# A change to a kernel

A Trainium2 kernel in raw Bass. Each change is traced through the code before it is run; then its result is given, and at the end why.

## The inputs

From the reference program:

~~~python
D_MODEL = 1024
BATCH = 1
SEQ = 512
DEPTH = 2
CHUNK = 64
N_A = DEPTH // 2
N_B = DEPTH - N_A
CONV_WIDTH = 3
N_HEADS = 16
HEAD_DIM = D_MODEL // N_HEADS
D_FF = -(-8 * D_MODEL // (3 * 256)) * 256
Q_BLOCK = 128
N_MOD = 6
LN_EPS = 1e-5
DEEPNORM_ALPHA = (2.0 * DEPTH) ** 0.25
DEEPNORM_BETA = (8.0 * DEPTH) ** -0.25
DEPTH_2 = 1
MLA_HEADS = 4
QK_NOPE = 128
QK_ROPE = 64
V_HEAD = 128
Q_LORA = 256
KV_LORA = 256
QK_HEAD = QK_NOPE + QK_ROPE
MLA_WIDTH = MLA_HEADS * V_HEAD
HG_HEADS = 4
HG_DK = 128
HG_DV = 128
HG_FDIM = HG_HEADS * HG_DK
HG_WIDTH = HG_HEADS * HG_DV
D_MIX = MLA_WIDTH + HG_WIDTH
D_FF_2 = -(-8 * D_MODEL // (3 * 256)) * 256
PLE_DIM = 256
ROPE_THETA = 10000.0
EPS = 1e-6
IN_SIZES = (Q_LORA, KV_LORA, QK_ROPE, HG_FDIM, HG_FDIM, HG_FDIM, HG_WIDTH, HG_WIDTH)
D_IN = sum(IN_SIZES)
IN_SPLITS = tuple(int(v) for v in np.cumsum(IN_SIZES)[:-1])
_drawn_inputs = setup_inputs
def setup_inputs(seed=0):
    out = dict(first_inputs(seed))
    for name, value in second_inputs(seed + 1).items():
        if name != "x":
            out[name + "_2"] = value
    return out
def setup_inputs(seed=0):
    import zlib
    import numpy as np
    out = dict(_drawn_inputs(seed))
    spreads = {}
    factors = {'b_ada': 3.555,
     'b_ada_kv': 8.0,
     'w_k': 3.313,
     'w_f': 8.0,
     'b_f': 4.729,
     'attn_w_q': 3.316,
     'g_qa_2': 8.0,
     'g_kva_2': 8.0,
     'g_qn_2': 8.0,
     'g_kn_2': 8.0,
     'lb_param_2': 64.0,
     'g_ple_2': 200.0,
     'g_hgo_2': 8.0,
     'g_ffn_2': 7.414,
     'p_2': 3.195,
     'w_ple_gate_2': 4.554,
     'w_ple_proj_2': 3.2}
    for name, (base, spread) in spreads.items():
        noise = np.random.default_rng([zlib.crc32(name.encode()), seed]).standard_normal(out[name].shape)
        drawn = base * np.exp(spread * noise) if base else spread * noise
        out[name] = __import__('jax').numpy.asarray(drawn.astype(out[name].dtype))
    for name, factor in factors.items():
        out[name] = (out[name] * factor).astype(out[name].dtype)
    return out
~~~

## The kernel

This version passes the check below. Parts that the changes do not touch are left out, as marked.

~~~python
from contextlib import ExitStack
from itertools import zip_longest
import numpy as np
import concourse.bass as bass
from concourse import mybir
F32 = mybir.dt.float32
F32R = mybir.dt.float32r
I32 = mybir.dt.int32
ALU = mybir.AluOpType
ACT = mybir.ActivationFunctionType
P = 128
S = 512
D = 1024
DT = D // P
# ... lines 15 to 28 left out
FIRST_STEPS = 8
C_IDENT, C_ONES, C_MEAN, C_MASK, C_TRIF, C_TRIB, C_ROT, C_RESET, C_FREQ, C_HALF = 0, 128, 256, 384, 512, 576, 640, 768, 1280, 1281
C_COLS = 1283
PAIR_COLS = 4 * P
def constant_table():
# ... lines 34 to 36 left out
    t[:, C_MEAN:C_MEAN + P] = 1 / D
# ... lines 38 to 51 left out
    half, pair = P // 2, np.zeros((P, PAIR_COLS), np.float32)
    for n in range(2):
        rows = slice(n * half, (n + 1) * half)
# ... lines 55 to 59 left out
    def __init__(self, sem, by=1):
        self.sem, self.by, self.n = sem, by, 0
class Marks:
    def __init__(self):
        self.signals, self.table, self.counting = [], {}, True
    def counter(self, sem, by=1):
        self.signals.append(Signal(sem, by))
        return self.signals[-1]
    def mark(self, signal, *event):
        signal.n += signal.by
        if self.counting:
            self.table[event] = (signal, signal.n)
        return signal.sem, signal.by
# ... lines 73 to 76 left out
    def due(self, seen, *events):
        if self.counting:
            return []
        need = {}
        for event in events:
            if event is not None:
                s, n = self.table[event]
                if n > max(seen.get(s, 0), need.get(s, 0)):
                    need[s] = n
        seen.update(need)
        return [(s.sem, n) for s, n in need.items()]
# ... lines 88 to 94 left out
    return home[:, start * S:start * S + n * width].rearrange("p (n w) -> p n w", n=n)
def wide(ap):
    return ap.unsqueeze(2).to_broadcast((P, NCH, CHUNK))
def chunks(ap):
    return ap.rearrange("p (n c) -> p n c", n=NCH)
def program(nc, t, out):
    with ExitStack() as ctx:
# ... lines 102 to 108 stand in the diff
        keys_landed = [signal(f"keys_landed{i}", 16) for i in range(2)]
        forget_landed = [signal(f"forget_landed{i}", 16) for i in range(2)]
        out_stored = signal("out_stored", 16)
        w_landed = [signal(f"w_landed{i}", 16) for i in range(3)]
        mod_landed = [signal(f"mod_landed{i}", 16) for i in range(2)]
        first_landed = [signal(f"first_landed{i}", 16) for i in range(FIRST_STEPS)]
        bank_full, turned_full, sums_full = signal("bank_full"), signal("turned_full"), signal("sums_full")
        scores_full, values_full = signal("scores_full"), signal("values_full")
        hi_cut, act_moved, act_curve = signal("hi_cut"), signal("act_moved"), signal("act_curve")
        act_operand, act_state = signal("act_operand"), signal("act_state")
        lo_cut, dve_bank, dve_stream = signal("lo_cut"), signal("dve_bank"), signal("dve_stream")
        dve_small, dve_operand, dve_mods = signal("dve_small"), signal("dve_operand"), signal("dve_mods")
        dve_state, dve_probs = signal("dve_state"), signal("dve_probs")
        pool_operand, pool_stream, pool_state = signal("pool_operand"), signal("pool_stream"), signal("pool_state")
# ... lines 123 to 137 left out
        X = tiles(x_home, DT)
        oh, off = at("operand_hi", DT * S, F32R)
        ol = at("operand_lo", DT * S, F32R)[0]
        H_hi, H_lo = tiles(oh, DT), tiles(ol, DT)
# ... lines 142 to 156 left out
        vecs = at("vectors", 256, F32)[0]
        mods = at("modulations", 14 * DT, F32)[0]
# ... lines 159 to 164 left out
        B = [ctx.enter_context(nc.psum_tensor(f"bank{i}", [P, S], F32)) for i in range(8)]
        ident, ones, mean_w = (cst[:, c:c + P] for c in (C_IDENT, C_ONES, C_MEAN))
# ... lines 167 to 191 left out
        def vcol(name, i=0, n=1, rows=P):
            c = COLUMN[name] + i
            return vecs[0:rows, c:c + n]
        SEGS = [("w_ada", 0, i) for i in range(6)] + [("w_ada", 1, 0), ("w_ada", 1, 1), ("w_ada_kv", 0, 0),
                ("w_ada_kv", 0, 1)] + [("w_ada", 1, i) for i in (2, 3, 4, 5)]
        STEPS = 4 * len(SEGS)
        first_slot = m_raw + [v for v in (a_home[:, 0:4 * S], a_home[:, 4 * S:8 * S], a_home[:, 8 * S:12 * S],
                                          a_home[:, 12 * S:16 * S], g_home[:, 8 * S:12 * S], g_home[:, 12 * S:16 * S])]
        mod_slot = lambda g: first_slot[g] if g < FIRST_STEPS else m_raw[g % 2]
        def mod_of(*seg):
            n = SEGS.index(seg)
            return mods[:, n * DT:(n + 1) * DT], ("mods", n)
# ... lines 204 to 222 left out
        for j in range(DT // 2):
            for part, name in ((1, "conv_c"), (2, "conv_v"), (0, "conv_b")):
                put_full(name, t["conv_w_in"][0], [part * D + j * COL])
        put_full("conv_out", t["conv_w_out"][0], span(0, D))
        put_ffn("ffn0", t["ffn_w_gate"][0], t["ffn_w_up"][0], t["ffn_w_down"][0])
        put_full("fox_q", t["attn_w_q"][0], span(0, D))
        for c0 in span(0, D):
            put_full("fox_k", t["w_k"], [c0])
            put_full("fox_v", t["w_v"], [c0])
        put_full("fox_o", t["attn_w_o"][0], span(0, D))
# ... lines 233 to 256 left out
        put_full("mix_o", t["w_o_2"][0], span(0, D))
        put_ffn("ffn2", t["w_gate_2"][0], t["w_up_2"][0], t["w_down_2"][0])
        put_plain("ple_proj", t["w_ple_proj_2"][0], 0, 2, 0, 1024)
        put_full("ple_gate", t["w_ple_gate_2"][0], span(0, D))
# ... lines 261 to 292 left out
        mod_c = cols[:, 30 * DT:31 * DT]
        RR, R = slice(0, ROPE), slice(0, FOX_HEADS)
        cw = lambda j, d: vcol("conv_w", j * DT + d)
        xn = view(g_home, 0, TT, D)
# ... lines 297 to 307 left out
        v_nat = [g_home[:, n * S:n * S + D] for n in (8, 10, 20, 22)]
# ... lines 309 to 368 left out
        rk_of = lambda h: X[6 + h % 2]
# ... lines 370 to 383 left out
        class Scan:
# ... lines 385 to 394 left out
            def before(self, h):
# ... lines 396 to 400 left out
        forward = Scan(0, X[0:6], B[6], B[7], 0)
        backward = [Scan(1, home, B[6 * (1 - h % 2)], B[6 * (1 - h % 2) + 1], 1 + h % 3)
                    for h, home in enumerate((X[0:6], A[0:6], A[6:12], X[0:6]))]
# ... lines 404 to 445 left out
        o_nat = view(g_home, 4, TT, D)
        def sync_program(e):
# ... lines 448 to 458 left out
            def load_mod(g):
                if g >= STEPS or g < loaded["mod"]:
                    return
                loaded["mod"] += 1
                name, layer, i = SEGS[g // 4]
                q = g % 4
                src = t[name][layer] if name == "w_ada" else t[name]
                src = src.rearrange("(p k) n -> p k n", k=DT)[:, 2 * q:2 * q + 2, i * GS:(i + 1) * GS]
                if g >= FIRST_STEPS:
                    for s in due(seen, ("mod_used", g - 2 if g >= FIRST_STEPS + 2 else g - FIRST_STEPS)):
                        e.wait_ge(*s)
                e.dma_start(mod_slot(g).rearrange("p (k n) -> p k n", k=2), src).then_inc(
                    *mark(first_landed[g] if g < FIRST_STEPS else mod_landed[g % 2], "mod", g))
            def load_forget(p):
                for s in due(seen, ("forget_stored",), ("fox_max", p - 2, 2) if p >= 2 else ("mods", len(SEGS) - 1)):
                    e.wait_ge(*s)
                for hh in range(2):
                    e.dma_start(fox_fb(p, hh), forget_sums[2 * p + hh:2 * p + hh + 1, :].to_broadcast((P, S))).then_inc(
                        *mark(forget_landed[p % 2], "forget", p))
            def load_keys(pair):
                for s in due(seen, ("keys_stored",), ("spilled",), ("mla_max", TT - 1) if pair else None):
                    e.wait_ge(*s)
# ... lines 481 to 493 stand in the diff
            for i in range(N):
                if i == where["z_cq"][0]:
                    for s in due(seen, ("rms_low", 0, DT - 1)):
                        e.wait_ge(*s)
                    e.dma_start(pos_i, t["positions_2"].to_broadcast((P, S))).then_inc(*mark(pos_landed, "pos"))
                    for s in due(seen, ("x_normed", DT - 1), ("rms_full", 0, DT - 1), ("rms_sq", 0, DT - 1)):
                        e.wait_ge(*s)
# ... lines 501 to 519 left out
                load_mod(FIRST_STEPS + i + 1)
# ... lines 521 to 529 left out
                        load_forget(p)
            for i in range(TT):
                for s in due(seen, ("o", i, 0), ("o", i, 1)):
                    e.wait_ge(*s)
                e.dma_start(out[0, i * P:(i + 1) * P, :], o_nat[:, i, :]).then_inc(*mark(out_stored, "out"))
            for s in due(seen, ("out",)):
                e.wait_ge(*s)
# ... lines 537 to 543 stand in the diff
                ins.then_inc(*mark(sums_full, "mod_sum", seg))
            def take(i):
                g = FIRST_STEPS + i
                if g % 4 == 0 and 2 <= g // 4 - 1 < len(SEGS):
                    mod_sum(g // 4 - 1)
            def product(i, hi, lo, hi_of, lo_of, start=True, stop=True, order=None, before=()):
                _, kt, n, _ = plan[i]
                wh, wl, pos = w_tile(i, False), w_tile(i, True), place_of[i]
                order = list(order or range(kt))
                for k in order:
                    for b in range(n // P):
                        bank, c = bank_at(pos + b)[:, :], slice(b * P, (b + 1) * P)
                        first, last = start and k == order[0], k == order[-1]
                        for s in due(seen, ("hi", i), hi_of(k), emptied(pos + b) if first else None,
                                     *(before if first else ())):
                            e.wait_ge(*s)
                        e.matmul(bank, wh[:, k, c], hi[k], start=first, stop=False)
                        for s in due(seen, ("lo", i)):
                            e.wait_ge(*s)
                        e.matmul(bank, wl[:, k, c], hi[k], start=False, stop=False)
                        for s in due(seen, lo_of(k)):
                            e.wait_ge(*s)
                        ins = e.matmul(bank, wh[:, k, c], lo[k], start=False, stop=stop and last)
                        if last and stop:
                            ins.then_inc(*mark(bank_full, "full", pos + b))
                        elif last and b == n // P - 1:
                            ins.then_inc(*mark(bank_full, "half", i))
                if stop:
                    marks.table[("used", i)] = marks.table[("full", pos + n // P - 1)]
                else:
                    marks.table[("used", i)] = marks.table[("half", i)]
            def product_tokens(i, hi_of, lo_of):
                wh, wl, pos = w_tile(i, False), w_tile(i, True), place_of[i]
                for ti in range(TT):
                    bank, c = bank_at(pos + ti)[:, 0:COL], slice(ti * P, (ti + 1) * P)
                    for s in due(seen, ("hi", i), ("lo", i), emptied(pos + ti)):
                        e.wait_ge(*s)
                    for k in range(DT):
                        for s in due(seen, hi_of(k), lo_of(k)):
                            e.wait_ge(*s)
                        e.matmul(bank, H_hi[k][:, c], wh[:, k, :], start=k == 0, stop=False)
                        e.matmul(bank, H_hi[k][:, c], wl[:, k, :], start=False, stop=False)
                        ins = e.matmul(bank, H_lo[k][:, c], wh[:, k, :], start=False, stop=k == DT - 1)
# ... lines 587 to 602 left out
            def ln_sums(n):
                parts = ((x_total, x_squares, ("total", n, 5), ("sq_added", n, 5)),
                         (X[6], sq_ring[1], ("shifted", n, 6), ("sq", n, 6)), (X[7], sq_ring[0], ("shifted", n, 7), ("sq", n, 7)))
                for i, (x, x2, x_ready, x2_ready) in enumerate(parts):
                    last = i == 2
                    for s in due(seen, x_ready, (("vecs",), ("centred", 0, DT - 1), ("fox_o_lo", FOX_PAIRS - 1), ("centred", 2, DT - 1))[n]):
# ... lines 609 to 618 left out
            def residual(name, parts, hi, lo, hi_of, lo_of, n_ln=None, order=None):
                for c, i in enumerate(where[name]):
# ... lines 621 to 624 left out
                    product(i, hi[k0:], lo[k0:], lambda k: hi_of(k0 + k), lambda k: lo_of(k0 + k), h == 0, h == parts - 1, order)
                    if c == 2 * parts - 1 and n_ln is not None:
                        ln_mean(n_ln)
            def ffn(name, n_ln, hi_of, lo_of):
                for part in range(2):
                    for j, g, u in ffn_chunks(name, part)[0]:
                        take(g)
                        product(g, H_hi, H_lo, hi_of, lo_of)
                        take(u)
                        product(u, H_hi, H_lo, hi_of, lo_of)
                    residual(f"{name}_down{part}", 2, G_hi, G_lo, lambda f: ("ghi", name, FFN_PARTS[part][0] + f),
                             lambda f: ("glo", name, FFN_PARTS[part][0] + f), n_ln if part == 1 else None)
            for s in due(seen, ("small",), ("cleared",)):
                e.wait_ge(*s)
# ... lines 639 to 658 stand in the diff
            ln_sums(1)
            for i in where["fox_q"]:
                take(i)
                product(i, H_hi, H_lo, lambda k: ("h", "ln", 1, k), lambda k: ("hlo", "ln", 1, k))
            h_kv, l_kv = (lambda k: ("h", "kv", k)), (lambda k: ("hlo", "kv", k))
            for k in range(DT):
                wh, wl = (w[:, k * P:(k + 1) * P] for w in (fgate_hi, fgate_lo))
                for s in due(seen, ("fgate",), h_kv(k), ("centred", 1, DT - 1)):
                    e.wait_ge(*s)
                e.matmul(B[6][:, :], wh, H_hi[k], start=k == 0, stop=False)
                e.matmul(B[6][:, :], wl, H_hi[k], start=False, stop=False)
                for s in due(seen, l_kv(k)):
                    e.wait_ge(*s)
                ins = e.matmul(B[6][:, :], wh, H_lo[k], start=False, stop=k == DT - 1)
            ins.then_inc(*mark(sums_full, "forget_in"))
            take(where["fox_k"][0])
            product(where["fox_k"][0], H_hi, H_lo, h_kv, l_kv)
# ... lines 676 to 678 left out
            def fox_scores(p, x):
                start = 0
                for i in FOX_TILES[x]:
                    n = (i + 1) * P
                    for hh in range(2):
                        r = slice(FOX_DIM * hh, FOX_DIM * hh + FOX_DIM)
# ... lines 685 to 690 left out
                for i in FOX_TILES[x]:
                    n = (i + 1) * P
                    for half in range(2):
                        for hh in range(2):
                            r = slice(FOX_DIM * hh, FOX_DIM * hh + FOX_DIM)
# ... lines 696 to 701 left out
            def fox_turn(p, x):
                last = (p, x - 1) if x else (p - 1, 2)
                before = [("fox_pt", *last, hh) for hh in range(2)] if p or x else [("normed", 1, DT - 1)]
                for hh in range(2):
                    bank, c = (turn_bank[0], 2 * P * hh) if x == 2 else (turn_bank[hh], 0)
                    for i in FOX_TILES[x]:
                        for j in range(i + 1):
                            for s in due(seen, ("prob", p, hh, i), *before):
                                e.wait_ge(*s)
                            ins = e.transpose(bank[:, c:c + P], fox_probs(hh, i)[:, j * P:(j + 1) * P], ident)
                            c += P
                    ins.then_inc(*mark(turned_full, "fox_turned", p, x, hh))
            def fox_values(p):
                for j in range(TT):
                    for hh in range(2):
                        r, h = slice(FOX_DIM * hh, FOX_DIM * hh + FOX_DIM), 2 * p + hh
# ... lines 718 to 723 left out
            def fox_unit(i, b, ks):
                name, pos = plan[i][0], place_of[i] + b
                wh, wl = w_tile(i, False), w_tile(i, True)
                for k in ks:
# ... lines 728 to 730 left out
                    if name == "fox_v":
                        bank, c = bank_at(pos)[:, 0:COL], slice(b * P, (b + 1) * P)
                        for s in due(seen, ("lo", i)):
                            e.wait_ge(*s)
                        e.matmul(bank, H_hi[k][:, c], wh[:, k, :], start=first, stop=False)
                        e.matmul(bank, H_hi[k][:, c], wl[:, k, :], start=False, stop=False)
                        ins = e.matmul(bank, H_lo[k][:, c], wh[:, k, :], start=False, stop=last)
                    else:
                        bank, c = bank_at(pos)[:, :], slice(b * P, (b + 1) * P)
                        hi, lo = (O_hi, O_lo) if name == "fox_o" else (H_hi, H_lo)
# ... lines 741 to 760 left out
            for i in where["fox_o"][2:]:
                product(i, O_hi, O_lo, lambda k: ("fox_o_hi", k), lambda k: ("fox_o_lo", k))
# ... lines 763 to 777 left out
            def z_product(name, j=0):
                i = where[name][j]
                take(i)
                product(i, H_hi, H_lo, hz, lz)
            def turn_by(x, bank, event, *before):
                for s in due(seen, *before):
# ... lines 784 to 821 left out
            def mla_values_in(ti):
                pos, c = place_of[CKV] + TT + ti, slice(ti * P, (ti + 1) * P)
# ... lines 824 to 861 left out
            e.transpose(B[6][0:HT, P:2 * P], mla_r[:, HT:2 * HT], ident).then_inc(*mark(turned_full, "keys_turned"))
            z_product("z_ff", 0)
            bank_left = lambda n: ("emptied", max(pos for pos in range(place_of[mla_first]) if bank_line[pos] == n))
            def mla_scores(u):
                q = slice(u % TT * P, (u % TT + 1) * P)
# ... lines 867 to 870 left out
                for hh, h in enumerate(heads_of(u)):
                    r = slice(ROPE * hh, ROPE * hh + ROPE)
# ... lines 873 to 904 left out
            def mix_unit(c, b, k):
                i = where["mix_o"][c]
                bank, cc = bank_at(place_of[i] + b)[:, :], slice(b * P, (b + 1) * P)
# ... lines 908 to 915 left out
            def rec_pairs(sc, h):
                w = sc.way
                for n in range(NCH):
                    r, c = slice(CHUNK * (n % 2), CHUNK * (n % 2) + CHUNK), slice(n * CHUNK, (n + 1) * CHUNK)
                    o = slice(n // 2 * CHUNK, n // 2 * CHUNK + CHUNK)
# ... lines 921 to 926 left out
                for i in range(TT):
                    ins = e.transpose(sc.odd[:, i * P:(i + 1) * P], sc.el[:, i * P:(i + 1) * P], ident)
                ins.then_inc(*mark(turned_full, "rec_turned", w, h))
            def rec_old(sc, h):
                if sc.fwd:
                    return [("fwd_moved", h - 1), ("rec_chain", 0, h - 1)] if h else [("keys_moved",), ("mods", len(SEGS) - 1)]
# ... lines 933 to 937 left out
            def rec_states(sc, h):
                w = sc.way
                for n in range(NCH):
                    r = slice(CHUNK * (n % 2), CHUNK * (n % 2) + CHUNK)
# ... lines 942 to 945 left out
            def rec_output(sc, h):
                w = sc.way
                for i in range(TT):
                    c = slice(i * P, (i + 1) * P)
# ... lines 950 to 952 left out
                    before = [n for n in (2 * i, 2 * i + 1) if n != sc.order[0]]
                    for n in before:
                        c = slice(n * CHUNK, (n + 1) * CHUNK)
                        ins = e.matmul(sc.even[:, c], sc.state(h, n), sc.bs[:, c], start=False, stop=n == before[-1], skip_group_check=True)
# ... lines 957 to 989 left out
            for c, i in enumerate(where["mix_o"]):
                product(i, mix_hi, mix_lo, mix_event(("mla_hi", "rhi")), mix_event(("mla_lo", "rlo")), c >= 2, True,
# ... lines 992 to 1002 left out
            for k in range(2):
                for i in range(TT):
                    for s in due(seen, ("p",), ("emptied", place_of[where["mix_o"][-1]] + 1)):
                        e.wait_ge(*s)
                    ins = e.transpose(B[6 + k][:, i * P:(i + 1) * P], view(e_home, 0, TT, 2 * P)[:, i, k * P:(k + 1) * P], ident)
# ... lines 1008 to 1011 left out
            for d in range(DT):
                if d == DT // 2:
                    rms_spread(2)
                pos, c = place_of[i] + d, slice(d * P, (d + 1) * P)
# ... lines 1016 to 1025 left out
            for i in where["ple_gate"]:
                take(i)
                product(i, H_hi, H_lo, lambda k: ("h", "rms", 2, k), lambda k: ("rms_low", 2, k))
            for i in range(TT):
                for half in range(2):
                    n = 2 * i + half
                    for m in range(4):
# ... lines 1033 to 1035 left out
                        ins = e.transpose(B[n % 4][:, m * P:(m + 1) * P], X[d][:, i * P:(i + 1) * P], ident)
                    ins.then_inc(*mark(turned_full, "o_turned", i, half))
        def scalar_program(e):
            seen = {}
            cuts = [0]
            def cut(i):
                if i >= N or i < cuts[0]:
                    return
                cuts[0] += 1
                n = plan[i][1] * plan[i][2]
                for s in due(seen, ("w", i), ("used", i - 2) if i >= 2 else None, ("lo", i - 2) if i >= 2 else None):
                    e.wait_ge(*s)
                e.activation(w_hi[i % 2][:, 0:n], w_raw[i % 3][:, 0:n], ACT.Copy).then_inc(*mark(hi_cut, "hi", i))
            def take(i):
                cut(i)
                cut(i + 1)
            def empty(pos, dst, func, event, *before, scale=1.0):
                for s in due(seen, ("full", pos), *before):
                    e.wait_ge(*s)
                e.activation(dst, bank_at(pos)[:, :], func, scale=scale).then_inc(*mark(act_moved, *event))
                marks.table[("emptied", pos)] = marks.table[event]
            def split(dst, src, event, *before):
                for s in due(seen, *before):
                    e.wait_ge(*s)
                e.activation(dst, src, ACT.Copy).then_inc(*mark(act_operand, *event))
            def operand_hi(event, d, a, b, *before):
                for s in due(seen, *before):
                    e.wait_ge(*s)
                e.activation(H_hi[d], X[d], ACT.Identity, scale=a[:, d:d + 1], bias=b[:, d:d + 1]).then_inc(
                    *mark(act_operand, *event, d))
            def square(dst, src, event, *before):
                for s in due(seen, *before):
# ... lines 1068 to 1071 left out
            def ln_gather(n, d):
                if d == 2:
# ... lines 1074 to 1076 left out
                    e.activation(x_shift, B[4][:, :], ACT.Copy, scale=D / (2 * P)).then_inc(*mark(act_moved, "shift", n))
                for i in range(0 if d == 2 else d, d + 1) if d >= 2 else ():
                    dst = x_squares if i == 0 else sq_ring[(i - 1) % 2]
                    square(dst, X[i], ("sq", n, i), ("shifted", n, i), sq_free(n, i))
# ... lines 1081 to 1084 left out
            def residual(name, parts, n_ln=None, rms=None):
                for c, i in enumerate(where[name]):
                    take(i)
                    if c % parts == parts - 1:
                        for d in (2 * (c // parts), 2 * (c // parts) + 1):
                            if n_ln is not None:
                                ln_gather(n_ln, d)
                            if rms is not None:
                                square(x_squares if d == 0 else sq_ring[(d - 1) % 2], X[d], ("sq", "rms", rms, d), ("x_added", name, d),
# ... lines 1094 to 1107 left out
                                  hidden_free(name, part, f))
                    residual(f"{name}_down{part}", 2, n_ln if part == 1 else None, rms if part == 1 else None)
            for s in due(seen, ("c",)):
                e.wait_ge(*s)
            e.activation(c_act[:, :], c_act[:, :], ACT.Silu).then_inc(*mark(act_curve, "c_act"))
            e.dma_start(cst[:, :], t["constants"][:, 0:C_COLS]).then_inc(*mark(small_landed, "small"))
            for s in due(seen, ("cleared",)):
# ... lines 1115 to 1128 stand in the diff
                for b in range(2):
                    empty(place_of[i] + b, gate_ring[(2 * j + b) % 4], ACT.Copy, ("conv_gate", 2 * j + b),
                          ("conv_u", 2 * j + b - 4) if j >= 2 else ("hlo", "conv", DT - 1))
                take(where["conv_v"][j])
                take(where["conv_b"][j])
                for b in range(2):
                    d = 2 * j + b
                    split(G_hi[d], conv_ring[d % 2], ("ghi", "conv", d), ("conv_y", d))
            residual("conv_out", 1, 0)
            def ln_operand(n, sets=True):
                ln_root(n)
                if sets:
                    for d in range(DT):
                        operand_hi(("h", "ln", n), d, col_at(n, 0), col_at(n, 1), ("normed", n, d), ("ln_cols", n))
# ... lines 1143 to 1148 left out
            for s in due(seen, ("mods", len(SEGS) - 1)):
                e.wait_ge(*s)
            e.dma_start(pair_raw[:, 0:PAIR_COLS], t["constants"][:, C_COLS:C_COLS + PAIR_COLS]).then_inc(*mark(pair_landed, "pair_raw"))
            for j, i in enumerate(where["fox_q"]):
                if j == 2:
                    for s in due(seen, ("wf",), ("ln_sums", 1)):
                        e.wait_ge(*s)
                    e.activation(fgate_hi[:, :], wf_flat, ACT.Copy).then_inc(*mark(act_operand, "fgate_hi"))
                take(i)
                for b in range(2):
                    empty(place_of[i] + b, Q[2 * j + b], ACT.Copy, ("q_moved", 2 * j + b), scale=FOX_DIM ** -0.5)
            for d in range(DT):
                operand_hi(("h", "kv"), d, col_at(1, 2), col_at(1, 3), ("used", where["fox_q"][-1]), ("kv_cols",))
# ... lines 1162 to 1173 left out
            e.activation(pair_r[:, :], pair_raw[:, 0:PAIR_COLS], ACT.Copy).then_inc(*mark(act_operand, "pair_masks"))
            def fox_key(j, b):
                empty(place_of[where["fox_k"][j]] + b, K[2 * j + b], ACT.Copy, ("k_moved", 2 * j + b))
            def fox_value_in(j, ti):
# ... lines 1178 to 1180 left out
                e.activation(v_nat[ti][:, j * COL:(j + 1) * COL], bank_at(pos)[:, 0:COL], ACT.Copy).then_inc(*mark(act_moved, "emptied", pos))
# ... lines 1182 to 1196 left out
            def fox_move(p, x):
                for s in due(seen, ("fox_turned", p, x, 1 if x == 2 else 0), ("fox_value", p - 1) if p else ("f_scan",)):
                    e.wait_ge(*s)
                if x == 2:
                    dst = e_home[:, 12 * S:20 * S].rearrange("p (h j q) -> p h j q", h=2, j=TT)[:, :, 0:2, P:2 * P]
                    ins = e.activation(dst, turn_bank[0][:, :].rearrange("p (h j q) -> p h j q", h=2, j=2), ACT.Copy)
                else:
                    c = 0
                    for i in FOX_TILES[x]:
                        ins = e.activation(probt_view(0)[:, 0:i + 1, i * P:(i + 1) * P],
                                           turn_bank[0][:, c:c + (i + 1) * P].rearrange("p (j q) -> p j q", j=i + 1), ACT.Copy)
                        c += (i + 1) * P
                ins.then_inc(*mark(act_moved, "fox_pt", p, x, 0))
            for step in FOX:
# ... lines 1211 to 1227 left out
                elif step[0] == "values":
# ... lines 1229 to 1231 left out
                    e.activation(O_hi[p], value_bank(p)[:, :], ACT.Copy).then_inc(*mark(act_operand, "fox_o_hi", p))
# ... lines 1233 to 1236 left out
            for d in range(DT):
                square(rms_wide[d % 4], X[d], ("rms_sq", 0, d), ("x_normed", d), ("rms_sums", 0, d - 4) if d >= 4 else ("ln_sums", 3))
# ... lines 1239 to 1242 left out
            def rms_operand(n):
                for d in range(DT):
                    split(H_hi[d], full_ring[d % 3], ("h", "rms", n, d), ("rms_full", n, d))
            rms_root(0, "rms_root")
            rms_operand(0)
            def keep(name, j, bufs, func, event, *before):
                i = where[name][j]
                take(i)
                for b in range(2):
                    empty(place_of[i] + b, bufs[2 * j + b], func, (event, 2 * j + b), *before)
            keep("z_cq", 0, lat[0:2], ACT.Copy, "lat", ("mods", len(SEGS) - 1))
# ... lines 1254 to 1274 left out
            for b in range(2):
                empty(place_of[i] + b, lat[2 + b], ACT.Copy, ("lat", 2 + b))
# ... lines 1277 to 1284 left out
            empty(place_of[i], kr, ACT.Copy, ("kr",))
            latent_root(1)
            latent_split(0)
            def value_in(j):
                i = where["z_v"][j]
                take(i)
                for ti in range(TT):
# ... lines 1292 to 1294 left out
                    e.activation(v2[:, ti, j * COL:(j + 1) * COL], bank_at(pos)[:, 0:COL], ACT.Copy).then_inc(
                        *mark(act_moved, "emptied", pos))
# ... lines 1297 to 1310 left out
            for ti in range(TT):
                empty(place_of[CKV] + TT + ti, v_mla[ti], ACT.Copy, ("v_mla", ti))
# ... lines 1313 to 1325 left out
            def rec_logs(sc, h):
                w, old = sc.way, sc.before(h)
# ... lines 1328 to 1330 left out
            def rec_exps(sc, h):
                w, old = sc.way, sc.before(h)
# ... lines 1333 to 1349 left out
            def z_out(i, b):
# ... lines 1351 to 1353 left out
                if b == 0:
                    empty(place_of[i], dst[n], ACT.Copy, ("z_moved", i))
                else:
# ... lines 1357 to 1359 left out
                    e.activation(dst[n], dst[n], func).then_inc(*mark(act_moved, event, n))
# ... lines 1361 to 1369 left out
            for step in MIXER:
# ... lines 1371 to 1380 left out
                elif step[0] == "turn" and step[2] == 0:
# ... lines 1382 to 1384 left out
                    e.activation(mla_pt(0), B[4][:, :], ACT.Copy).then_inc(*mark(act_moved, "mla_pt", u, 0))
                elif step[0] == "out":
# ... lines 1387 to 1389 left out
                    e.activation(pair_cols(gh, u), B[5][:, 0:2 * P].rearrange("p (h n) -> p h n", h=2), ACT.Copy).then_inc(
                        *mark(act_operand, "mla_hi", u))
                elif step[0] == "rec":
# ... lines 1393 to 1398 left out
                    elif stage == "mask":
                        for s in due(seen, ("rec_turned", way, h), ("rec_el", way, h)):
                            e.wait_ge(*s)
                        e.activation(sc.kk, sc.odd[:, :], ACT.Copy).then_inc(*mark(act_state, "rec_kt", way, h))
                    elif stage == "added" and sc.fwd:
                        for s in due(seen, ("rec_out", 0, h)):
                            e.wait_ge(*s)
                        e.activation(ff[h], sc.even[:, :], ACT.Copy).then_inc(*mark(act_moved, "fwd_moved", h))
# ... lines 1407 to 1416 left out
            for k in range(2):
                for s in due(seen, ("p_turned", k), ("rms_sums", 2)):
                    e.wait_ge(*s)
                e.activation(full_ring[k], B[6 + k][:, :], ACT.Copy).then_inc(*mark(act_moved, "p_moved", k))
# ... lines 1421 to 1424 left out
            for d in range(DT):
                empty(place_of[i] + d, E[2 + d], ACT.Copy, ("proj", d))
# ... lines 1427 to 1433 left out
            for i in range(TT):
                for s in due(seen, ("o_turned", i, 1), ("used", where["ffn2_down1"][-1])):
                    e.wait_ge(*s)
                e.activation(o_nat[:, i, S:2 * S], B[(2 * i + 1) % 4][:, :], ACT.Copy).then_inc(*mark(act_moved, "o", i, 1))
        def vector_program(e):
            seen = {}
            cuts = [0]
            def cut(i):
                if i >= N or i < cuts[0]:
                    return
                cuts[0] += 1
                n = plan[i][1] * plan[i][2]
                for s in due(seen, ("w", i), ("hi", i), ("used", i - 2) if i >= 2 else None):
                    e.wait_ge(*s)
                e.tensor_tensor(w_lo[i % 2][:, 0:n], w_raw[i % 3][:, 0:n], w_hi[i % 2][:, 0:n].bitcast(F32), ALU.subtract).then_inc(
                    *mark(lo_cut, "lo", i))
            def mod_add(seg):
                name, layer, i = SEGS[seg]
                c = COLUMN["b_ada"] + (layer * 6 + i) * DT if name == "w_ada" else COLUMN["b_ada_kv"] + i * DT
                for s in due(seen, ("mod_sum", seg), ("vecs",)):
                    e.wait_ge(*s)
                e.tensor_tensor(mods[:, seg * DT:(seg + 1) * DT], B[7][:, 0:DT], vecs[:, c:c + DT], ALU.add).then_inc(
                    *mark(dve_mods, "mods", seg))
            def mod_step(g):
                if g < STEPS:
                    acc, q = m_acc[g // 4 % 2], g % 4
                    for kk in range(2):
                        w, ck = mod_slot(g)[:, kk * GS:(kk + 1) * GS], c_act[:, 2 * q + kk:2 * q + kk + 1]
                        if q == 0 and kk == 0:
                            for s in due(seen, ("mod", g), ("c_act",), ("mod_sum", g // 4 - 2) if g >= 8 else None):
                                e.wait_ge(*s)
                            e.tensor_scalar(acc[:, :], w, ck, None, ALU.mult).then_inc(*mark(dve_mods, "mod_half", g))
                        else:
                            for s in due(seen, ("mod", g), ("mod_half", g) if kk else ("mod_used", g - 1)):
# ... lines 1468 to 1474 stand in the diff
                cut(i + 1)
                mod_step(FIRST_STEPS + i)
            def small(dst, event, emit_ready, a, s1, op0, s2=None, op1=None):
                for s in due(seen, *emit_ready):
                    e.wait_ge(*s)
                if op1 is None:
                    e.tensor_scalar(dst, a, s1, None, op0).then_inc(*mark(dve_small, *event))
# ... lines 1482 to 1487 left out
            def modulation(n, c, g, b, scale, shift, event):
                (sc, sc_event), (sh, sh_event) = mod_of(*scale), mod_of(*shift)
                small(col_at(n, c), (event, "one"), [sc_event, ("vecs",)], sc, 1.0, ALU.add)
                pair(col_at(n, c + 1), (event, "b"), [(event, "one")], col_at(n, c), b, ALU.mult)
                pair(col_at(n, c), (event, "g"), [(event, "b")], col_at(n, c), g, ALU.mult)
                pair(col_at(n, c + 1), (event,), [(event, "g"), sh_event], col_at(n, c + 1), sh, ALU.add)
            def ln_columns(n):
# ... lines 1495 to 1500 left out
                small(col_at(n, 4), ("stream_g", n), [], g, ALPHA, ALU.mult)
                small(col_at(n, 5), ("stream_cols", n), [], b, ALPHA, ALU.mult)
            def operand_lo(event, d, tag):
                for s in due(seen, ("h", *tag, d), ("operand", *tag, d)):
                    e.wait_ge(*s)
                e.tensor_tensor(H_lo[d], full_ring[d % 3], H_hi[d].bitcast(F32), ALU.subtract).then_inc(*mark(dve_operand, *event, d))
            def diagonals(dst, r, event, *ready):
                for s in due(seen, *ready):
                    e.wait_ge(*s)
                for i in range(TT):
                    ins = e.tensor_scalar(dst[:, i * P:(i + 1) * P], ident, r[:, i:i + 1], None, ALU.mult)
                ins.then_inc(*mark(dve_small, *event))
            def newton(r, v, w, event, ready):
                pair(w, (event, "a", *ready[1:]), [ready], r, r, ALU.mult)
                pair(w, (event, "b", *ready[1:]), [(event, "a", *ready[1:])], w, v, ALU.mult)
                small(w, (event, "c", *ready[1:]), [(event, "b", *ready[1:])], w, -0.5, ALU.mult, 1.5, ALU.add)
                pair(r, (event, *ready[1:]), [(event, "c", *ready[1:])], r, w, ALU.mult)
            def ln_gather(n, d):
                name = LN_STREAM[n][0]
                if d == 1:
                    for s in due(seen, ("x_added", name, 0), ("x_added", name, 1)):
                        e.wait_ge(*s)
                    e.tensor_tensor(x_total, X[0], X[1], ALU.add).then_inc(*mark(dve_stream, "ln_pair", n))
                for i in range(0 if d == 2 else d, d + 1) if d >= 2 else ():
                    for s in due(seen, ("shift", n), ("x_added", name, i), ("ln_pair", n)):
                        e.wait_ge(*s)
                    e.tensor_tensor(X[i], X[i], x_shift, ALU.subtract).then_inc(*mark(dve_stream, "shifted", n, i))
            def normalise(n):
                v, r, w, mu = (stat[:, 4 * i:4 * i + TT] for i in range(4))
                small(mu, ("ln_mu", n), [("ln_sums", n), ("diag", "ln", n - 1) if n else None], B[5][:, 0:TT], 1.0 / D, ALU.mult)
                small(v, ("ln_stat", n), [], B[5][:, TT:2 * TT], 1.0 / D, ALU.mult, LN_EPS, ALU.add)
                pair(w, ("ln_mu2", n), [("ln_mu", n)], mu, mu, ALU.mult)
                pair(v, ("ln_var0", n), [("ln_mu2", n)], v, w, ALU.subtract)
                small(v, ("ln_var", n), [("ln_var0", n)], v, LN_EPS, ALU.max)
                def centre(d):
                    for s in due(seen, ("ln_sums", n), ("shifted", n, d)):
                        e.wait_ge(*s)
                    e.tensor_tensor(X[d], X[d], B[6][:, :], ALU.subtract).then_inc(*mark(dve_stream, "centred", n, d))
# ... lines 1539 to 1545 left out
                for d in range(DT):
                    for s in due(seen, ("spread", "ln", n), ("centred", n, d)):
                        e.wait_ge(*s)
                    e.tensor_tensor(X[d], X[d], B[4][:, :], ALU.mult).then_inc(*mark(dve_stream, "normed", n, d))
# ... lines 1550 to 1555 left out
            def residual(name, parts, gate=None, gate_event=None, n_ln=None, x_ready=None):
                for c, i in enumerate(where[name]):
                    take(i)
                    if c % parts == parts - 1:
                        for b in range(2):
# ... lines 1561 to 1563 left out
                            if gate is None:
                                ins = e.tensor_tensor(X[d], bank_at(pos)[:, :], X[d], ALU.add)
                            else:
                                ins = e.scalar_tensor_tensor(out=X[d], in0=bank_at(pos)[:, :], scalar=gate[:, d:d + 1], in1=X[d],
# ... lines 1568 to 1572 left out
            def ffn(name, seg=None, n_ln=None, x_ready=None):
                count = 0
                for part in range(2):
# ... lines 1576 to 1583 left out
                            e.tensor_tensor(prod_ring[count % 4], bank_at(pos)[:, :], gate_ring[count % 4], ALU.mult).then_inc(
                                *mark(dve_bank, "prod", name, count))
                            marks.table[("emptied", pos)] = marks.table[("prod", name, count)]
                            count += 1
                    gate, gate_event = mod_of(*seg) if seg else (None, None)
                    down = f"{name}_down{part}"
                    residual(down, 2, gate, gate_event, n_ln if part else None,
# ... lines 1591 to 1603 stand in the diff
            for d in range(DT):
                operand_lo(("hlo", "conv"), d, ("conv",))
            for j in range(DT // 2):
                take(where["conv_c"][j])
                i = where["conv_v"][j]
                take(i)
                for b in range(2):
                    d, pos = 2 * j + b, place_of[i] + b
                    u, c = u_ring[d % 2], conv_ring[d % 2]
                    for s in due(seen, ("full", pos), ("conv_gate", d), ("ghi", "conv", d - 2) if j else None,
                                 ("glo", "conv", d - 2) if j else None, ("conv_2", d - 2) if j else None):
# ... lines 1615 to 1732 left out
            def rms_root(n):
                v, r = stat[:, 0:TT], stat[:, TT:2 * TT]
                small(v, ("rms_var", n), [("rms_sums", n), ("diag", "ln", 3)], B[5][:, 0:TT], 1.0 / D, ALU.mult, RMS_EPS, ALU.add)
# ... lines 1736 to 1739 left out
            def rms_operand(n, gain, x_ready):
                for d in range(DT + 1):
                    if d < DT:
# ... lines 1743 to 1745 left out
                        e.scalar_tensor_tensor(out=full_ring[d % 3], in0=X[d], scalar=gain[:, d:d + 1], in1=B[4][:, :], op0=ALU.mult,
                                               op1=ALU.mult).then_inc(*mark(dve_stream, "rms_full", n, d))
                    if d % 2 == 0 and d > 0:
                        for s in due(seen, ("h", "rms", n, d - 1), ("rms_full", n, d - 1)):
                            e.wait_ge(*s)
                        e.tensor_tensor(H_lo[d - 1], full_ring[(d - 1) % 3], H_hi[d - 1].bitcast(F32), ALU.subtract).then_inc(
# ... lines 1752 to 1785 left out
            pair(lmax, ("l_max",), [("vecs",)], l0, l1, ALU.max)
# ... lines 1787 to 1793 left out
            small(oml, ("lower",), [("l_low",)], low, -1.0, ALU.mult, 1.0, ALU.add)
            def latent_root(half):
                v, r = stat[:, 0:TT], stat[:, TT:2 * TT]
                small(v, ("lat_var", half), [("lat_sums", half)], B[5][:, 0:TT], 1.0 / (2 * P), ALU.mult, RMS_EPS, ALU.add)
# ... lines 1798 to 1808 left out
            def rotated(x, bank, event, turned, before=None):
                for s in due(seen, turned, ("sin",), before):
# ... lines 1811 to 1999 left out
            for j, i in enumerate(where["ple_gate"]):
                take(i)
                for b in range(2):
# ... lines 2003 to 2008 left out
                    e.tensor_tensor(X[d], X[d], gate_ring[d % 4], ALU.add).then_inc(*mark(dve_stream, "x_last", d))
# ... lines 2010 to 2013 left out
        def gpsimd_program(e):
            seen = {}
            def operand(tag, d, a, b, *ready):
                for s in due(seen, ("hlo", *tag, d - 3) if d >= 3 else None, *ready):
                    e.wait_ge(*s)
                e.tensor_scalar(full_ring[d % 3], X[d], a[:, d:d + 1], b[:, d:d + 1], ALU.mult, ALU.add).then_inc(
                    *mark(pool_operand, "operand", *tag, d))
            def affine(n):
                for d in range(DT):
# ... lines 2023 to 2025 left out
                    e.tensor_scalar(X[d], X[d], col_at(n, 4)[:, d:d + 1], col_at(n, 5)[:, d:d + 1], ALU.mult, ALU.add).then_inc(
# ... lines 2027 to 2056 left out
            sh, sh_event = mod_of("w_ada", 0, 0)
            for d in range(DT):
                operand(("conv",), d, mod_c, sh, ("mod_c",), sh_event, ("x_moved", d))
            for d in range(DT):
                for s in due(seen, ("h", "conv", d), ("operand", "conv", d)):
                    e.wait_ge(*s)
                e.tensor_scalar(X[d], X[d], ALPHA, None, ALU.mult).then_inc(*mark(pool_stream, "x_alpha", d))
# ... lines 2064 to 2092 left out
            for d in range(DT):
                for s in due(seen, ("normed", 3, d)):
                    e.wait_ge(*s)
                e.tensor_scalar(X[d], X[d], g[:, d:d + 1], b[:, d:d + 1], ALU.mult, ALU.add).then_inc(*mark(pool_stream, "x_normed", d))
# ... lines 2097 to 2179 left out
~~~

## The check

Each version is built for the chip and then run in the instruction-level simulator with its race detector on. The run must end, and the outputs must be finite and agree with the reference within bounds. A version can fail by a data race, a semaphore race, a deadlock, NaN or inf, wrong values, a read of memory that it has not written, or a refusal by the build. The simulator fills memory that was never written with NaN and refuses most reads of bytes that still belong to an earlier tile. The race detector takes semaphore waits and drains, with what follows from them, as order. Queue order serves between TensorE's matmuls and transposes, except in the row-tile case below; on another engine it does not order a compute instruction's write after an earlier compute instruction's read, whatever the distance. It also counts as data races, when nothing orders them, two engines on one PSUM bank and 32-partition quadrant, reads included; two matmuls from different row tiles of one tiling mode into one bank and quadrant; and two Pool instructions in which different Q7 cores both read or both write the same 16 partitions, the cores being counted from each operand's start partition. A wait on an engine's compute instruction covers its earlier compute instructions. Most reads of SBUF or PSUM bytes last written under another tensor's name are refused, padding included.

## Change 1, to the kernel above

~~~diff
--- before.py
+++ after.py
@@ -102,7 +102,8 @@
         marks = Marks()
         mark, due = marks.mark, marks.due
         signal = lambda name, by=1: marks.counter(ctx.enter_context(nc.semaphore(name)), by)
-        small_landed, c_landed, x_landed = (signal(n, 16) for n in ("small_landed", "c_landed", "x_landed"))
+        small_landed, c_landed = signal("small_landed", 16), signal("c_landed", 16)
+        x_landed = [signal(f"x_landed{i}", 16) for i in range(2)]
         pos_landed, p_landed, wf_landed = (signal(n, 16) for n in ("pos_landed", "p_landed", "wf_landed"))
         pair_landed, forget_stored = signal("pair_landed", 16), signal("forget_stored", 16)
         spill_stored, spill_loaded, keys_stored = (signal(n, 16) for n in ("spill_stored", "spill_loaded", "keys_stored"))
@@ -481,13 +482,11 @@
                 for h in (2 * pair, 2 * pair + 1):
                     e.dma_start(rk_of(h), key_scales[h:h + 1, :].to_broadcast((P, S))).then_inc(*mark(keys_landed[pair], "rk", pair))
             e.dma_start(c_act[:, :], t["c"].rearrange("a (p k) -> (a p) k", k=DT)).then_inc(*mark(c_landed, "c"))
-            for g in range(3):
+            for g in range(FIRST_STEPS):
                 load_mod(g)
-            e.dma_start(xn, t["x"].rearrange("a (i p) d -> p (a i) d", p=P)).then_inc(*mark(x_landed, "x"))
-            for s in due(seen, ("small",)):
-                e.wait_ge(*s)
-            for g in range(3, FIRST_STEPS):
-                load_mod(g)
+            for half in range(2):
+                c = slice(half * D // 2, (half + 1) * D // 2)
+                e.dma_start(xn[:, :, c], t["x"].rearrange("a (i p) d -> p (a i) d", p=P)[:, :, c]).then_inc(*mark(x_landed[half], "x", half))
             for i in range(3):
                 load_w(i)
             load_mod(FIRST_STEPS)
@@ -537,7 +536,7 @@
         def tensor_program(e):
             seen = {}
             def mod_sum(seg):
-                for s in due(seen, ("mod_used", 4 * seg + 3), ("mods", seg - 1) if seg else ("vecs",), ("small",)):
+                for s in due(seen, ("mod_used", 4 * seg + 3), ("mods", seg - 1) if seg else None, ("small",)):
                     e.wait_ge(*s)
                 for j in range(DT):
                     ins = e.matmul(B[7][:, j:j + 1], m_acc[seg % 2][:, j * P:(j + 1) * P], ones_col, start=True, stop=True)
@@ -639,20 +638,20 @@
             for table in range(2):
                 ins = e.transpose(B[6][:, table * P:(table + 1) * P], rowbuf[table][:, 0:P], ident)
             ins.then_inc(*mark(turned_full, "vecs_turned"))
+            mod_sum(0)
             for d in range(DT):
-                for s in due(seen, ("x",), ("x_moved", d - 4) if d >= 4 else None):
+                for s in due(seen, ("x", d // (DT // 2)), ("x_moved", d - 4) if d >= 4 else None):
                     e.wait_ge(*s)
                 for i in range(TT):
-                    ins = e.transpose(B[d % 4][:, i * P:(i + 1) * P], xn[:, i, d * P:(d + 1) * P], ident)
+                    ins = e.transpose(B[2 + d % 4][:, i * P:(i + 1) * P], xn[:, i, d * P:(d + 1) * P], ident)
                 ins.then_inc(*mark(turned_full, "x_turned", d))
-            mod_sum(0)
             mod_sum(1)
             h0, l0_ = (lambda k: ("h", "conv", k)), (lambda k: ("hlo", "conv", k))
             for j in range(DT // 2):
                 for name in ("conv_c", "conv_v", "conv_b"):
                     i = where[name][j]
                     take(i)
-                    product(i, H_hi, H_lo, h0, l0_, before=[("x_moved", DT - 1)])
+                    product(i, H_hi, H_lo, h0, l0_, before=[("x_moved", DT - 1)] if name != "conv_c" else ())
             residual("conv_out", 1, G_hi, G_lo, lambda f: ("ghi", "conv", f), lambda f: ("glo", "conv", f), 0)
             ln_sums(0)
             ffn("ffn0", 1, lambda k: ("h", "ln", 0, k), lambda k: ("hlo", "ln", 0, k))
@@ -1115,14 +1114,16 @@
                 e.wait_ge(*s)
             for dst, src in SMALL:
                 e.dma_start(dst, src).then_inc(*mark(small_landed, "small"))
-            for d in range(DT):
-                for s in due(seen, ("x_turned", d)):
-                    e.wait_ge(*s)
-                e.activation(X[d], B[d % 4][:, :], ACT.Copy).then_inc(*mark(act_moved, "x_moved", d))
-            cut(0)
             sh, sh_event = mod_of("w_ada", 0, 0)
-            for d in range(DT):
-                operand_hi(("h", "conv"), d, mod_c, sh, ("mod_c",), sh_event, ("x_moved", d))
+            for d in range(DT + 3):
+                if d < DT:
+                    for s in due(seen, ("x_turned", d)):
+                        e.wait_ge(*s)
+                    e.activation(X[d], B[2 + d % 4][:, :], ACT.Copy).then_inc(*mark(act_moved, "x_moved", d))
+                if d == DT - 2:
+                    cut(0)
+                if d >= 3:
+                    operand_hi(("h", "conv"), d - 3, mod_c, sh, ("mod_c",), sh_event, ("x_moved", d - 3))
             for j in range(DT // 2):
                 i = where["conv_c"][j]
                 take(i)
@@ -1468,7 +1469,7 @@
                                 e.wait_ge(*s)
                             e.scalar_tensor_tensor(out=acc[:, :], in0=w, scalar=ck, in1=acc[:, :], op0=ALU.mult, op1=ALU.add).then_inc(
                                 *mark(dve_mods, "mod_used" if kk else "mod_half", g))
-                if g % 4 == 0 and (g == 4 or 12 <= g <= STEPS):
+                if g % 4 == 0 and 12 <= g <= STEPS:
                     mod_add(g // 4 - 1)
             def take(i):
                 cut(i)
@@ -1591,13 +1592,13 @@
                              (lambda d: ("x_added", f"{name}_down0", d)) if part else x_ready)
             for b in rowbuf:
                 e.memset(b[:, 0:P], 0.0).then_inc(*mark(dve_small, "cleared"))
-            for g in range(4):
+            for g in range(FIRST_STEPS - 1):
                 mod_step(g)
             for s in due(seen, ("vecs_turned",)):
                 e.wait_ge(*s)
             e.tensor_copy(vecs[:, :], B[6][:, 0:2 * P]).then_inc(*mark(dve_small, "vecs"))
-            for g in range(4, FIRST_STEPS):
-                mod_step(g)
+            mod_add(0)
+            mod_step(FIRST_STEPS - 1)
             mod_add(1)
             small(mod_c, ("mod_c",), [("mods", 1)], mod_of("w_ada", 0, 1)[0], 1.0, ALU.add)
             cut(0)
~~~

### Trace

1. The hunks, in order.
 - Semaphores: `x_landed` becomes a list of two, each counting by 16.
 - Sync: all eight `load_mod(g)` come before x, the `("small",)` wait is dropped, and x arrives as two column halves of `xn`.
 - `mod_sum`: seg 0 no longer waits for `("vecs",)`. It touches `B[7]` and `m_acc`.
 - Tensor start: `mod_sum(0)` moves before the x transposes, which use `B[2 + d % 4]` in place of `B[d % 4]`. `conv_c` loses its `before`.
 - Scalar: x moves and `operand_hi` are interleaved over 11 trips, with `cut(0)` at d = 6.
 - `mod_step`: the `g == 4` case of `mod_add` is removed.
 - Vector start: steps 0 to 6, `vecs`, `mod_add(0)`, step 7, `mod_add(1)`.

2. Semaphores and the x load. `c` is 0:512, then 512:1024. `xn[:, :, c]` is [128, 4, 512] and the source slice has the same shape. Each DMA increments its own semaphore to 16, so no two transfers in flight share a count. The Trainium skill's DMA page warns against such sharing, and the split avoids it. The transposes wait for `("x", d // (DT // 2))`: d = 0..3 need half 0 and read columns 0..511; d = 4..7 need half 1 and read 512..1023. d = 3 ends at column 512 and d = 4 starts there. Closed by that index.

3. Do the early mod loads land on x or on anything still in use? `xn = view(g_home, 0, TT, D)` covers 4 * 1024 columns, that is `g_home` 0 to 8S. The slots taken by g = 2..7 are `a_home` 0:16S and `g_home` 8S:16S. These are disjoint from `xn` and from each other. `len(first_slot)` must be 8, which fits `m_raw` holding two.
 The removed wait stood only for the arrival of the small tables. Could `rowbuf` share these slots? Its address is left out. However, the old wait ordered the loads after the small DMAs, not after the transposes that read `rowbuf`, so such sharing would have raced already with g = 3..7. The slot reuse wait for g = 8, `("mod_used", 0)`, is unchanged, and `loaded["mod"]` still runs 0..7 and then 8.

4. `mod_sum(0)` without `("vecs",)`. PE order is: vecs transposes into `B[6]`, then `mod_sum(0)` into `B[7][:, 0:8]`. Vector may be reading `B[6]` in `e.tensor_copy(vecs[:, :], B[6][:, 0:2 * P])` at that moment, but that is another bank. `m_acc[0]` is complete at `("mod_used", 3)`, which is still waited for, and `("small",)` covers the constants. Each matmul has start=True, stop=True on its own column, so clearing bits in the bank does no harm: nothing accumulates there.
 Did the old wait protect a later PE write of `B[6]`? `mod_sum(1)` waits for `("mods", 0)`. That comes from vector's `mod_add(0)`, which waits for `("vecs",)`, and `ln_sums(0)` names `("vecs",)` as well. Closed.

5. Vector order by hand. Steps 0..3 fill `m_acc[0]`; 4, 5 and 6 go to `m_acc[1]`, so PE reading `m_acc[0]` in `mod_sum(0)` meets no write. Vector then waits for `vecs_turned`, which PE issued before blocking on `("mod_used", 3)`, so there is no cycle. `mod_add(0)` waits for `("mod_sum", 0)` and `("vecs",)`; the second is the semaphore for the same-engine read after write. Step 7 waits for `("mod_used", 6)`. `mod_add(1)` waits for `("mod_sum", 1)`.
 Is any `mod_add` lost or doubled? With the `g == 4` case gone, seg 0 and seg 1 are explicit, and g = 12 gives seg 2. Each happens once. The first write of `m_acc[0]` again is at g = 8, and it waits for `("mod_sum", 0)`. `mod_sum(1)` overwrites `B[7]` only after `("mods", 0)`, which orders it after vector's read.

6. x transposes and banks. d = 0..3 go to `B[2]`, `B[3]`, `B[4]`, `B[5]`. d = 4 returns to `B[2]` and waits for `("x_moved", 0)`; d = 7 goes to `B[5]` and waits for `("x_moved", 3)`. The scalar reads use the same `B[2 + d % 4]`. Vector's reads at this stage are in `B[6]` and `B[7]`, and GpSimd cannot touch PSUM. No pair of engines meets in a bank here.

7. Can the interleaved scalar loop deadlock? Trips 0..2 only move. Trip 3 moves X[3] and then `operand_hi` for 0 waits for `("mod_c",)`. `mod_c` needs `("mods", 1)`, which needs `mod_sum(1)`, and PE issues that after all eight x transposes. Those need at most `("x_moved", 3)`, and move 3 precedes the blocking operand. `mod_sum(1)` also needs `("mod_used", 7)` and `("mods", 0)`, both from vector without any later scalar work. The chain closes with exactly zero moves to spare; an offset of 2 would have hung.
 Trips 4..7 move and do operands 1..4; trips 8, 9 and 10 do operands 5, 6 and 7. Every d in 0..7 gets one move and one operand.

8. `cut(0)` at d = 6: scalar waits for `("w", 0)` only. Vector's `cut(0)` after `mod_c` waits for `("hi", 0)`. Scalar reaches it after operands 0..2, none of which needs vector beyond `mod_c`. GpSimd's operand for d = 3 waits for `("hlo", "conv", 0)`, which vector issues after its cut; scalar does not wait on GpSimd in this loop. No cycle.

9. X hazards. `operand_hi` for d - 3 waits for `("x_moved", d - 3)`, covering the same-engine read after write. GpSimd's multiply by `ALPHA` writes X[d] after `("h", "conv", d)` and its own operand. Moves for later d write other tiles. Closed.

10. `conv_c` without `before`. With j = 0, PE may start on operand 0 while scalar still reads `B[2]`..`B[5]` for moves 4..7. Which banks does it write? `conv_c` is the first `put_full`, giving positions 0 and 1; `bank_at` and the text that fixes its ring are left out. LN statistics take `B[4]`, `B[5]` and `B[6]`, which suits an early ring of `B[0]`..`B[3]`, so `conv_c[0]` would be on `B[0]` and `B[1]`, no longer read by any x move. `conv_v[0]`, positions 2 and 3, keeps `("x_moved", DT - 1)`, so `B[2]` and `B[3]` are protected. `conv_b` and every later product follow that wait on PE; `conv_c[1]` is after it too. Nothing printed contradicts this placement.
 The operands are still waited for piece by piece through `hi_of(k)`, `lo_of(k)`, `("hi", i)` and `("lo", i)`.

11. `gate_ring` and `G_hi` may share `g_home` with mod slots. The first scalar write to `gate_ring` after the loop waits for `("hlo", "conv", DT - 1)`, which follows `mod_c`, hence `("mod_used", 7)` and all x transposes. All first slots and `xn` have been read by then.

12. Weighing. No hunk shows a fault. The riskiest new access is `conv_c[0]` writing its banks while scalar reads `B[2]`..`B[5]`; it is closed by the shift to `B[2 + d % 4]` together with `before` on `conv_v`, given positions 0 and 1 on `B[0]` and `B[1]`. Next is the scalar offset of 3, closed by `("x_moved", d - 4)` needing no more than move 3. Forecast: the version passes.

Verdict before the run: it passes the check (chance of passing: 90 in 100).

### Result

The version passed the check. It also gave the right result on a Trainium2 chip.

## Why change 1 passed

A near version failed with a semaphore race:

~~~text
SemaphoreRace: PE (I-777) waits for semaphore $102 x_landed >= 16, which can be met by SP (I-92) (incremented it to 16) and also by SP (I-93) (incremented it to 32): on hardware the wait may pass after either.
~~~

From that version to this one:

~~~diff
--- before.py
+++ after.py
@@ -103,5 +103,6 @@
         mark, due = marks.mark, marks.due
         signal = lambda name, by=1: marks.counter(ctx.enter_context(nc.semaphore(name)), by)
-        small_landed, c_landed, x_landed = (signal(n, 16) for n in ("small_landed", "c_landed", "x_landed"))
+        small_landed, c_landed = signal("small_landed", 16), signal("c_landed", 16)
+        x_landed = [signal(f"x_landed{i}", 16) for i in range(2)]
         pos_landed, p_landed, wf_landed = (signal(n, 16) for n in ("pos_landed", "p_landed", "wf_landed"))
         pair_landed, forget_stored = signal("pair_landed", 16), signal("forget_stored", 16)
@@ -486,5 +487,5 @@
             for half in range(2):
                 c = slice(half * D // 2, (half + 1) * D // 2)
-                e.dma_start(xn[:, :, c], t["x"].rearrange("a (i p) d -> p (a i) d", p=P)[:, :, c]).then_inc(*mark(x_landed, "x", half))
+                e.dma_start(xn[:, :, c], t["x"].rearrange("a (i p) d -> p (a i) d", p=P)[:, :, c]).then_inc(*mark(x_landed[half], "x", half))
             for i in range(3):
                 load_w(i)
@@ -643,5 +644,5 @@
                     e.wait_ge(*s)
                 for i in range(TT):
-                    ins = e.transpose(B[d % 4][:, i * P:(i + 1) * P], xn[:, i, d * P:(d + 1) * P], ident)
+                    ins = e.transpose(B[2 + d % 4][:, i * P:(i + 1) * P], xn[:, i, d * P:(d + 1) * P], ident)
                 ins.then_inc(*mark(turned_full, "x_turned", d))
             mod_sum(1)
@@ -651,5 +652,5 @@
                     i = where[name][j]
                     take(i)
-                    product(i, H_hi, H_lo, h0, l0_, before=[("x_moved", DT - 1)])
+                    product(i, H_hi, H_lo, h0, l0_, before=[("x_moved", DT - 1)] if name != "conv_c" else ())
             residual("conv_out", 1, G_hi, G_lo, lambda f: ("ghi", "conv", f), lambda f: ("glo", "conv", f), 0)
             ln_sums(0)
@@ -1119,5 +1120,5 @@
                     for s in due(seen, ("x_turned", d)):
                         e.wait_ge(*s)
-                    e.activation(X[d], B[d % 4][:, :], ACT.Copy).then_inc(*mark(act_moved, "x_moved", d))
+                    e.activation(X[d], B[2 + d % 4][:, :], ACT.Copy).then_inc(*mark(act_moved, "x_moved", d))
                 if d == DT - 2:
                     cut(0)
~~~

The easiest place to break is the arrival of `xn`. Sync now issues two loads one after the other with no wait between them, and TensorE starts on the first half alone, through `("x", d // (DT // 2))`. Each load has its own count: `mark(x_landed[half], "x", half)`. Each wait is therefore for 16 on a semaphore that only one DMA raises.

The near version marked both loads on one `x_landed`. Half 0 was entered in the table as 16 and half 1 as 32. The message shows this: PE (I-777) waits for `x_landed >= 16`, which SP (I-92) or SP (I-93) can meet.

The deciding rule stands in the message and in the Trainium skill's DMA page. A DMA's 16 increments come from engines that finish independently, so two DMAs in flight on one semaphore can fill the count before the first has landed. The page asks for one semaphore per in-flight slot. The kernel before the change was safe with one semaphore because it had one x load.

The near version also differs in the x banks and in `before` for `conv_c`. The message names neither. Likely they only let `conv_c` start earlier.

The trace in hindsight. Step 2 decided it: two loads, two semaphores, 16 each, with the skill's warning about sharing. One statement in step 10, repeated in step 12, is false: PE cannot start `conv_c[0]` while scalar still has moves 4..7 to read. Its first matmul waits for `("hi", 0)`, and scalar's `cut(0)` comes after move 6, so only move 7, from `B[5]`, can still be open. The hazard is smaller than stated, and the forecast stands. Recounted: transpose 7 needs move 3, and trip 3 makes that move before the first operand blocks (step 7); scalar's `cut(0)` follows operands 0 to 2 (step 8).

Step 3 left open where `rowbuf` lies and argued that a shared slot would have raced before, step 10 inferred `bank_at` and the positions of `conv_c`, and step 11 allowed for unprinted addresses. The pass means that the checker met no conflict there; it does not print the map. Step 12 ranked the `conv_c` banks as the main risk, while the near failure was in the load that step 2 had closed. The offset of 2 said to hang in step 7 was not run.

To carry over. When one DMA is split into parts that are in flight together and a consumer waits for the first part alone, check that each part raises its own semaphore, since a shared count of 16 can be met by the other part's increments.
